# A change to a kernel

A Trainium2 kernel in Tile. Each change is traced through the code before it is run; then its result is given, and at the end why.

## The inputs

From the reference program:

~~~python
D_MODEL = 1024
BATCH = 1
SEQ = 512
DEPTH = 2
HEAD_DIM = 64
EPS = 1e-6
LRU_WIDTH = D_MODEL // 2
LRU_BLOCKS = 8
LRU_BLOCK = LRU_WIDTH // LRU_BLOCKS
LRU_CONV = 4
LRU_C = 8.0
SB_HEADS = 8
SB_WIDTH = SB_HEADS * HEAD_DIM
Q_BLOCK = 128
N_EVEN_SPLITS = 5
SWA_HEADS = D_MODEL // HEAD_DIM
SWA_KV_HEADS = 4
SWA_GROUP = SWA_HEADS // SWA_KV_HEADS
WINDOW = 128
D_FF = 2816
FFN_CONV = 3
N_EVEN = (DEPTH + 1) // 2
N_ODD = DEPTH // 2
N_MIXERS = 2
N_A = (DEPTH + 1) // 2
N_B = DEPTH // 2
N_SUB = 3
FFN_RES = 0.5
MLA_HEADS = 16
Q_LORA = 384
KV_LORA = 256
QK_NOPE = 64
QK_ROPE = 32
V_HEAD = 64
ROPE_THETA = 10000.0
DIL_GROUPS = ((128, 1), (512, 4), (2048, 16))
N_GROUPS = 3
DIL_HEADS = 16
DIL_HEAD_DIM = 64
DIL_BLOCK = 128
DIL_WIDTH = DIL_HEADS * DIL_HEAD_DIM
N_BUCKETS = 32
MAX_DISTANCE = 2048
_drawn_inputs = setup_inputs
def setup_inputs(seed=0):
    out = dict(first_inputs(seed))
    for name, value in second_inputs(seed + 1).items():
        if name != "x":
            out[name + "_2"] = value
    return out
def setup_inputs(seed=0):
    import zlib
    import numpy as np
    out = dict(_drawn_inputs(seed))
    spreads = {}
    factors = {'norm_mix_g': 8.0,
     'norm_ffn_g': 6.512,
     'ev_conv_b': 3.673,
     'ev_ba': 8.0,
     'ev_bx': 8.0,
     'ev_qn_g': 8.0,
     'ev_kn_g': 8.0,
     'od_qn_g': 8.0,
     'od_kn_g': 8.0,
     'od_sinks': 60.288,
     'ffn_conv_b': 8.0,
     'mla_q_norm_2': 64.0,
     'mla_kv_norm_2': 26.176,
     'norm_pre_2': 8.0,
     'norm_post_2': 8.0,
     'b_mod_2': 8.0,
     'ffn_w_gate_2': 3.416,
     'ffn_w_up_2': 3.176,
     'ffn_w_down_2': 3.186,
     'mla_w_in_2': 3.182,
     'mla_w_q_up_2': 3.504,
     'mla_w_kv_up_2': 3.199,
     'mla_w_o_2': 3.22,
     'dil_w_in_2': 3.238,
     'dil_w_o_2': 3.248,
     'rel_bias_2': 36.19}
    for name, (base, spread) in spreads.items():
        noise = np.random.default_rng([zlib.crc32(name.encode()), seed]).standard_normal(out[name].shape)
        drawn = base * np.exp(spread * noise) if base else spread * noise
        out[name] = __import__('jax').numpy.asarray(drawn.astype(out[name].dtype))
    for name, factor in factors.items():
        out[name] = (out[name] * factor).astype(out[name].dtype)
    return out
~~~

## The kernel

This version passes the check below. Parts that the changes do not touch are left out, as marked.

~~~python
from contextlib import ExitStack
import numpy as np
import concourse.bass as bass
import concourse.tile as tile
from concourse import mybir
F32 = mybir.dt.float32
F32R = mybir.dt.float32r
I32 = mybir.dt.int32
AF = mybir.ActivationFunctionType
ALU = mybir.AluOpType
PSUM = bass.MemoryType.PSUM
DRAM = bass.MemoryType.DRAM
SEQ, D, FF = 512, 1024, 2816
NB = D // 128
NFF = FF // 128
FF_PARTS = ((0, 6), (6, 4), (10, 6), (16, 6))
EPS = 1e-6
NEG = -1e30
ADA_LAG = 3
FIFTH_AFTER = 3
AHEAD = {2: 4, 8: 2}
SPREAD = {0: (4, 6)}
END_AFTER = dict(ffn=(0, 1, 2, 4), mixer=(0, 1, 2, 4, 5))
HALVES = (slice(0, 256), slice(256, 512))
FULL = slice(0, 512)
SLOTS = dict(h=16, y=9, o=12, v=8, t=12)
BANKS = dict(A=3, B=2, C=2, D=1)
NRAW = 3
NHL = 4
F1 = ("ffn_w_gate", "ffn_w_up", "ffn_w_down")
F2 = ("ffn_w_gate_2", "ffn_w_up_2", "ffn_w_down_2")
FIFTH = [(0, 4, 0, 128, "tt"), (4, 4, 0, 128, "tt"), (0, NB, 128, 128)]
LATER = [(0, NB, 0, 128), (0, 4, 128, 128, "tt"), (4, 4, 128, 128, "tt")]
WIDE = [(0, 4, 0, 256), (4, 4, 0, 256)]
HEAD_G = ("ev_qn_g", "ev_kn_g", "od_qn_g", "od_kn_g")
def tok_block(t):
    return lambda z: z[:, t * 128:(t + 1) * 128]
def tok_mod4(c):
    return lambda z: z.rearrange("p (m c) -> p c m", c=4)[:, c, :]
class Net:
    def __init__(self, ctx, tc, a):
        self.tc, self.nc, self.a = tc, tc.nc, a
        pool = lambda name, **k: ctx.enter_context(tc.tile_pool(name=name, bufs=1, **k))
        self.const, self.S, self.W, self.small = pool("const"), pool("s"), pool("w"), pool("small")
        self.psp = pool("psp", space=PSUM)
        self.dram = pool("dram", space=DRAM)
        self.queue, self.work = [], []
        self.n_dma = self.n_work = self.n_used = self.n_ring = 0
        self.raw, self.parts = {}, {}
        self.mod, self.gs, self.pg = {}, {}, {}
        self.flip = 0
        self.hold = True
        self.later_work = None
        self.last_silu = None
    def s(self, tag, name, dt=F32):
        return self.S.tile([128, 512], dt, tag=tag, name=name, bufs=SLOTS[tag])
    def s1(self, name, bufs, n=256):
        return self.S.tile([128, n], F32, tag=name, name=name, bufs=bufs)
    def tiny(self, tag, n, bufs=2, dt=F32):
        return self.small.tile([128, n], dt, tag=tag, name=tag, bufs=bufs)
    def ps(self, tag):
        return self.psp.tile([128, 512], F32, tag=tag, name="ps" + tag, bufs=BANKS[tag])
    def act(self, out, in_, func=AF.Copy, **k):
        return self.nc.scalar.activation(out=out, in_=in_, func=func, **k)
    def stt(self, out, in0, scalar, in1, op0=ALU.mult, op1=ALU.mult):
        self.nc.vector.scalar_tensor_tensor(out=out, in0=in0, scalar=scalar, in1=in1, op0=op0, op1=op1)
    def tt(self, out, in0, in1, op=ALU.mult, eng=None):
        (eng or self.nc.vector).tensor_tensor(out=out, in0=in0, in1=in1, op=op)
    def ts(self, out, in0, s1, s2=None, op0=ALU.mult, op1=None):
        k = {} if op1 is None else dict(op1=op1)
        self.nc.vector.tensor_scalar(out=out, in0=in0, scalar1=s1, scalar2=s2, op0=op0, **k)
    def copy(self, out, in_):
        self.nc.vector.tensor_copy(out=out, in_=in_)
    def mm(self, out, lhsT, rhs, start=True, stop=True, **k):
        self.nc.tensor.matmul(out=out, lhsT=lhsT, rhs=rhs, start=start, stop=stop, **k)
    def mm3(self, out, w, a, start, stop):
        self.mm(out, w[0], a[0], start, False)
        self.mm(out, w[0], a[1], False, False)
        self.mm(out, w[1], a[0], False, stop)
    def split(self, hi, lo, src):
        self.act(hi, src)
        self.tt(lo, src, hi, ALU.subtract)
    def hsplit(self, tag, src):
        hi, lo = self.s(tag, "hi", F32R), self.s(tag, "lo", F32R)
        self.split(hi, lo, src)
        return hi, lo
    def table(self, name, after=None):
        ins = self.nc.scalar.preload_act_table_set(name)
        self.after(ins, after)
        return ins
    def after(self, ins, prev):
        if prev is not None:
            self.tc.add_manual_dep(ins.ins, prev.ins.name, mybir.DependencyInfo(
                mybir.DependencyClass.NoSync, mybir.DependencyReason.DATA), reason="order")
    def plan_w(self, name, idx, k0, kt, c0, n, split=None, parts=None, use=True):
        ap = self.a[name]
        for i in idx:
            ap = ap[i]
        ap = ap.rearrange("(j p) n -> p j n", p=128)[:, k0:k0 + kt, c0:c0 + n]
        parts = parts or [(0, kt, c, 128) for c in range(0, n, 128)]
        self.queue.append(dict(ap=ap, kt=kt, n=n, split=split, parts=parts))
        i = len(self.queue) - 1
        if use:
            self.use(*[(i, p) for p in range(len(parts))])
        return i
    def use(self, *pieces):
        self.work += pieces
    def plan_vec(self, sub, vec):
        out = []
        src = self.ada_src[sub].rearrange("(j p) n -> p j n", p=128)
        for h in range(2):
            c0 = (self.ada_col[sub] + vec) * D + h * 512
            out += [dict(ap=src[:, 4 * m:4 * m + 4, c0:c0 + 512], kt=4, n=512, ada=(sub, vec, h, m)) for m in range(2)]
        return out
# ... lines 115 to 129 left out
    def _dma(self, i):
        c = self.queue[i]
        t = self.W.tile([128, 2048], F32, tag="raw", name="raw", bufs=NRAW)
        v = t[:, :c["kt"] * c["n"]].rearrange("p (k n) -> p k n", k=c["kt"])
        self.nc.sync.dma_start(out=v, in_=c["ap"])
        self.raw[i] = v
    def _piece(self, i, part):
        c = self.queue[i]
        raw = self.raw[i]
        if part is None:
            if "first" in c:
                self._first(raw, *c["first"])
# ... lines 142 to 144 left out
        if self.in_ring(i, part):
            hi = self.W.tile([128, 1024], F32R, tag="whi", name="whi", bufs=NHL)
            lo = self.W.tile([128, 1024], F32R, tag="wlo", name="wlo", bufs=NHL)
# ... lines 148 to 158 left out
    def in_ring(self, i, part):
        p = self.queue[i].get("parts")
        return part is not None and (self.queue[i]["split"] is not None or len(p[part]) == 4)
    def _ahead(self, n_hl=NHL):
        while self.n_work < len(self.work):
            i, part = self.work[self.n_work]
            ring = self.in_ring(i, part)
            slot = part is not None and not ring
            if ring and self.n_ring >= self.n_used + n_hl or part is not None and n_hl == 0 or slot and self.hold:
                break
            while self.n_dma < min(len(self.queue), i + NRAW):
# ... lines 170 to 175 left out
    def piece(self):
        key = self.order.pop(0)
        self.n_used += self.in_ring(*key)
        self._ahead()
        return self.parts.pop(key)
    def start(self):
        self.order = [w for w in self.work if w[1] is not None]
        self._ahead(0)
    def _ada(self, raw, sub, vec, h, m):
        self.ada_due(m == 0)
        sc = self.silu_c[0 if sub < 4 else 1]
        if m == 0:
            self.ada_acc = self.s1("ada", 1, 512)
        acc = self.ada_acc
        for k in range(4):
            i = 4 * m + k
            if i == 0:
                self.ts(acc, raw[:, 0, :], sc[:, :1])
            else:
                self.stt(acc, raw[:, k, :], sc[:, i:i + 1], acc, ALU.mult, ALU.add)
        if m:
            self.later_work = (self.n_work + ADA_LAG, lambda: self._ada_sum(acc, sub, vec, h))
    def ada_due(self, now=False):
        if self.later_work and (now or self.n_work >= self.later_work[0]):
            f, self.later_work = self.later_work[1], None
            f()
    def _ada_sum(self, acc, sub, vec, h):
        ps = self.ps("C")
        for g in range(4):
            self.mm(ps[32 * g:32 * g + 32, :128], self.ones[:, :32], acc[:, g * 128:(g + 1) * 128])
        row = self.small.tile([128, 128], F32, tag="adarow", name="adarow", bufs=1)
        self.copy(row, ps[:, :128])
        self.mm(ps[:, 128:256].rearrange("p (r g) -> p r g", g=4), row,
                self.ident.rearrange("p (g r) -> p r g", g=4))
        col = ps[:, 128:132]
        if sub not in self.mod:
# ... lines 212 to 218 left out
        if vec == 1:
            self.scaled_gain(sub)
        if vec == 2 and sub >= 4:
            g = self.tiny("pg", 8, bufs=3)
            c0 = self.colbase["norm_post_2"] + (sub - 4) * 8
            self.stt(g, md[:, 16:24], 1.0 if (sub - 4) % 3 == 1 else 0.5, self.cols[:, c0:c0 + 8])
            self.pg[sub] = g
    def plan_first(self, sub):
        src = self.ada_src[sub].rearrange("(j p) n -> p j n", p=128)
        c0 = self.ada_col[sub] * D
        for k in range(NB):
            ap = src[:, k, c0:c0 + 2 * D].rearrange("p (g n) -> p g n", g=4)
            self.queue.append(dict(ap=ap, kt=4, n=512, first=(sub, k)))
            self.work.append((len(self.queue) - 1, None))
    def _first(self, raw, sub, k):
        sc = self.silu_c[0 if sub < 4 else 1]
        if k == 0:
            self.first_sc = self.s("y", "first_sc").rearrange("p (k m) -> p k m", k=16)
            self.copy(self.first_sc[:, :8, :], sc.unsqueeze(2).to_broadcast([128, 8, 32]))
            self.first_ps = self.ps("D")
        ps = self.first_ps
# ... lines 240 to 243 left out
        row, out = self.s("y", "first_row"), self.ps("B")
        self.copy(row, ps)
        for i in range(4):
            sl = slice(i * 128, (i + 1) * 128)
            self.mm(out[:, sl].rearrange("p (r g) -> p r g", g=4), row[:, sl],
                    self.ident.rearrange("p (g r) -> p r g", g=4))
        md = self.mod[sub] = self.tiny("mod", 24, bufs=4)
        b0 = self.colbase["ada_b" if sub < 4 else "b_mod_2"] + self.ada_bias[sub]
# ... lines 252 to 254 left out
    def scaled_gain(self, sub):
        g = self.gs[sub] = self.tiny("gs", 8, bufs=3)
        self.stt(g, self.mod[sub][:, 8:16], 1.0, self.norm_g(sub), ALU.add, ALU.mult)
    def norm_g(self, sub):
        if sub < 4:
            c0 = self.colbase["norm_ffn_g" if sub % 2 else "norm_mix_g"] + sub // 2 * 8
        else:
            c0 = self.colbase["norm_pre_2"] + (sub - 4) * 8
        return self.cols[:, c0:c0 + 8]
    def col(self, name, i=0):
        c = self.colbase[name] + i
        return self.cols[:, c:c + 1]
    def cload(self, tag, name, n=512):
        t = self.s(tag, name)
        self.nc.scalar.dma_start(out=t[:, :n], in_=self.a[name])
        return t
    def setup(self):
        nc, a, cn = self.nc, self.a, self.const
        self.ident = cn.tile([128, 128], F32, name="ident")
# ... lines 274 to 281 left out
        self.cols = cn.tile([128, n], F32, name="cols")
        stage = [self.s("t", "stage") for _ in range((n + 127) // 128)]
        for k, (name, r) in enumerate(vecs):
# ... lines 285 to 296 left out
            if k == 1:
                nc.scalar.dma_start(out=self.ident, in_=a["k_ident"])
        for name in HEAD_G:
            i, o = divmod(self.colbase[name], 128)
            nc.gpsimd.dma_start(out=stage[i][o:o + 1, :128].rearrange("p (h d) -> p h d", h=2),
                                in_=a[name].unsqueeze(1).to_broadcast([1, 2, 64]))
        for name in ("blk2", "rev"):
            t = cn.tile([128, 128], F32, name=name)
            nc.gpsimd.dma_start(out=t, in_=a["k_" + name])
            setattr(self, name, t)
        self.ones = cn.tile([128, 128], F32, name="ones")
        nc.vector.memset(self.ones, 1.0)
        self.stage = stage
        self.columns(0)
        silu = cn.tile([128, 16], F32, name="silu_c")
        self.act(silu, self.cols[:, :16], AF.Silu)
        self.silu_c = [silu[:, :8], silu[:, 8:]]
        self.ada_src, self.ada_col, self.ada_bias = {}, {}, {}
        for sub in range(10):
            if sub < 4:
                self.ada_src[sub], self.ada_col[sub] = a["ada_w"][sub // 2], 3 * (sub % 2)
                self.ada_bias[sub] = sub * 24
            else:
                self.ada_src[sub], self.ada_col[sub] = a["w_mod_2"][(sub - 4) // 3], 3 * ((sub - 4) % 3)
                self.ada_bias[sub] = (sub - 4) * 24
    def columns(self, i):
        r = min(128, self.cols.shape[1] - 128 * i)
        ps = self.ps("C")
        self.nc.tensor.transpose(out=ps[:, :r], in_=self.stage[i][:r, :128], identity=self.ident[:r, :r])
        self.copy(self.cols[:, 128 * i:128 * i + r], ps[:, :r])
    def load_x(self):
        self.x = [self.const.tile([128, 512], F32, name=f"x{j}") for j in range(NB)]
        self.new_acc()
        for t in range(4):
            xin = [self.s("o", "xin"), self.s("o", "xin")]
            for g in range(2):
                self.nc.sync.dma_start(out=xin[g], in_=self.a["x"][0, t * 128:(t + 1) * 128, g * 512:(g + 1) * 512])
            for g in range(2):
                ps = self.ps("A")
                for i in range(4):
                    self.nc.tensor.transpose(out=ps[:, i * 128:(i + 1) * 128], in_=xin[g][:, i * 128:(i + 1) * 128],
                                             identity=self.ident)
                for i in range(4):
                    j = g * 4 + i
                    src, dst = ps[:, i * 128:(i + 1) * 128], self.x[j][:, t * 128:(t + 1) * 128]
                    if i % 2:
                        self.act(dst, src)
                    else:
                        self.copy(dst, src)
            if t % 2:
                for j in range(NB):
                    self.add_square(t // 2, self.x[j][:, HALVES[t // 2]])
    def store_x(self, half):
        for t in (2 * half, 2 * half + 1):
            for g in range(2):
                ps = self.ps("BC"[g])
                for i in range(4):
                    j = g * 4 + i
                    self.nc.tensor.transpose(out=ps[:, i * 128:(i + 1) * 128],
                                             in_=self.x[j][:, t * 128:(t + 1) * 128], identity=self.ident)
                o = self.s("t", "xout")
                if g:
                    self.act(o, ps)
                else:
                    self.copy(o, ps)
                self.nc.sync.dma_start(out=self.a["out"][0, t * 128:(t + 1) * 128, g * 512:(g + 1) * 512], in_=o)
    def new_acc(self):
        self.acc = [None, None]
    def add_square(self, half, src, bank=None):
        first = self.acc[half] is None
        if bank:
            sq = self.s1("sq", 3)
            self.act(sq, src, AF.Square)
            if first:
                self.acc[half] = self.ps(bank)
            self.sum_features(self.acc[half], sq, first)
        elif first:
            self.acc[half] = self.s1(f"acc{half}", 1)
            self.act(self.acc[half], src, AF.Square)
        else:
            sq = self.s1("sq", 3)
            self.act(sq, src, AF.Square)
            self.tt(self.acc[half], self.acc[half], sq, ALU.add)
    def sum_features(self, ps, sq, first):
        for t in range(2):
            sl = slice(t * 128, (t + 1) * 128)
            self.mm(ps[:, sl], sq[:, sl], self.ones, first and t == 0, True, skip_group_check=True)
    def rstd(self, acc, n=D):
        ps = acc
        if acc.shape[-1] == 256:
            ps = self.ps("C")
            self.sum_features(ps, acc, True)
        m, y, w = self.tiny("rm", 2), self.tiny("ry", 2), self.tiny("rw", 2)
        self.ts(m, ps[:, 0:256:128], 1.0 / n, EPS, ALU.mult, ALU.add)
        self.ts(y.bitcast(I32), m.bitcast(I32), 1, None, ALU.logical_shift_right)
        self.ts(y.bitcast(I32), y.bitcast(I32), -1, 0x5F3759DF, ALU.mult, ALU.add)
        for _ in range(3):
            self.stt(w, m, -0.5, y)
            self.tt(w, w, y)
            self.stt(y, w, 1.5, y, ALU.add, ALU.mult)
        for t in range(2):
            d = self.s1("diag", 2, 128)
            self.ts(d, self.ident, y[:, t:t + 1])
            self.mm(ps[:, 256 + t * 128:256 + (t + 1) * 128], self.ones, d, False, True, skip_group_check=True)
        return ps[:, 256:512]
    def modulate(self, sub, half, rb=None):
        if half == 0:
            self.h = ([self.s("h", f"hh{j}", F32R) for j in range(NB)], [self.s("h", f"hl{j}", F32R) for j in range(NB)])
        gs, md, sl = self.gs[sub], self.mod[sub], HALVES[half]
        rb = self.rstd(self.acc[half]) if rb is None else rb
        for j in range(NB):
            u = self.s1("u", 3)
            hh, hl = self.h[0][j][:, sl], self.h[1][j][:, sl]
            self.stt(u, self.x[j][:, sl], gs[:, j:j + 1], rb)
            self.act(hh, u, AF.Identity, bias=md[:, j:j + 1])
            self.stt(hl, u, md[:, j:j + 1], hh, ALU.add, ALU.subtract)
    def proj(self, out, w, acts, kts=range(NB), sl=FULL):
        for i, k in enumerate(kts):
            self.mm3(out[:, sl], (w[0][:, i, :], w[1][:, i, :]), (acts[0][k][:, sl], acts[1][k][:, sl]),
                     i == 0, i == len(kts) - 1)
    def proj_pieces(self, out, pieces, acts, sl):
        ks = [(k0 + i, w[0][:, i, :], w[1][:, i, :]) for k0, w in pieces for i in range(w[0].shape[1])]
        for n, (k, wh, wl) in enumerate(ks):
            self.mm3(out[:, sl], (wh, wl), (acts[0][k][:, sl], acts[1][k][:, sl]), n == 0, n == len(ks) - 1)
    def fifth(self):
        return [(0, self.piece()), (4, self.piece())]
    def proj_halves(self, outs, acts):
        ws = [self.fifth() if i == 4 else [(0, self.piece())] for i in range(len(outs))]
        for sl in HALVES:
            for out, w in zip(outs, ws):
                self.proj_pieces(out, w, acts, sl)
    def proj_next(self, tag, acts, kts=range(NB)):
        w = self.piece()
        ps = self.ps(tag)
        self.proj(ps, w, acts, kts)
        return ps
    def value_half(self, p, ws, acts, tb, tag, ptag):
        kts = [(k0 + i, w[0][:, i, :], w[1][:, i, :]) for k0, w in ws for i in range(w[0].shape[1])]
        ps = self.ps(ptag)
        for i in range(2):
            cut = tb(2 * p + i)
            o = ps[:, i * 256:(i + 1) * 256]
            for n, (k, wh, wl) in enumerate(kts):
                h, l = cut(acts[0][k]), cut(acts[1][k])
                self.mm(o, h, wh, n == 0, False)
                self.mm(o, h, wl, False, False)
# ... lines 443 to 446 left out
    def values_from(self, ws, acts, tb=tok_block, tag="v", ptag="A"):
        return [v for p in range(2) for v in self.value_half(p, ws, acts, tb, tag, ptag)]
    def values(self, acts, tb=tok_block, tag="v", ptag="A"):
        w0 = self.piece()
        w1 = self.piece()
        return self.values_from([(0, w0), (4, w1)], acts, tb, tag, ptag)
    def pair_and_values(self, acts, then=None):
# ... lines 454 to 457 left out
        for p, sl in enumerate(HALVES):
            for i in range(2):
                self.proj(outs[i], w[i], acts, sl=sl)
            if p and then:
                then(outs[0])
            v += self.value_half(p, [(0, w[2]), (4, w[3])], acts, tok_block, "v", "B")
            if p and then:
                then(outs[1])
            self.proj_pieces(outs[2], w5, acts, sl)
        return outs, v
    def plan_out(self, name, idx, k0, kt):
        for c in range(4):
            self.plan_w(name, idx, k0, kt, c * 256, 256)
    def plan_wide(self, name, idx, k0, kt):
        n = 1024 // kt
        for c in range(0, D, n):
            self.plan_w(name, idx, k0, kt, c, n, parts=[(0, kt, 0, n)])
    def plan_last(self, name, idx, k0, kt, tags=["vt"] * NB):
        if kt in (4, NB):
            self.plan_wide(name, idx, k0, 4)
            k0 += 4
        if kt == 4:
            return
        for c in range(4):
            self.plan_w(name, idx, k0, 4, c * 256, 256,
                        parts=[(0, 4, i * 128, 128, tags[2 * c + i]) for i in range(2)])
        if kt < NB:
            self.plan_wide(name, idx, k0 + 4, kt - 4)
    def plan_mixer_out(self, sub, name):
        k0 = AHEAD.get(sub, 0)
        if k0:
            self.plan_wide(name, (0,), 0, k0)
        self.plan_last(name, (0,), k0, NB - k0, ["tt"] * 4 + ["to"] * 4)
    def wide_pieces(self, kt):
        m = NB // kt
        for q in range(kt):
            w = self.piece()
            for i in range(m):
                sl = slice(i * 128, (i + 1) * 128)
                yield w[0][:, :, sl], w[1][:, :, sl]
    def last_pieces(self, kt):
        out = [[] for _ in range(NB)]
        if kt in (4, NB):
            for o, w in zip(out, self.wide_pieces(4)):
                o.append((0, w))
        if kt == 4:
            return out
        for o in out:
            o.append((4 if kt == NB else 0, self.piece()))
        if kt < NB:
            for o, w in zip(out, self.wide_pieces(kt - 4)):
                o.append((4, w))
        return out
    def out_part(self, sub, acts, kts, mode, nxt=None, ws=None):
        if mode in ("first", "mid"):
            for j, w in enumerate(ws or (self.piece() for _ in range(NB))):
                ps = self.ps("A")
                self.proj(ps, w, acts, kts)
                self.finish_block(sub, j, ps, FULL, mode)
            return
        self.ada_due(True)
        self.new_acc()
        ws = self.last_pieces(len(kts))
        self.hold = True
        ends = [self.end_half(sub, half, nxt) for half in range(2)]
        for half in range(2):
            sl = HALVES[half]
            for j in range(NB):
                ps = self.ps("A")
                ks = [(k0 + i, w[0][:, i, :], w[1][:, i, :]) for k0, w in ws[j] for i in range(w[0].shape[1])]
                for n, (i, wh, wl) in enumerate(ks):
                    k = kts[i]
                    self.mm3(ps[:, sl], (wh, wl), (acts[0][k][:, sl], acts[1][k][:, sl]), n == 0, n == len(ks) - 1)
                self.finish_block(sub, j, ps, sl, mode)
                if half and j in END_AFTER["mixer" if mode == "only" else "ffn"]:
                    next(ends[0], None)
                if half and j == FIFTH_AFTER:
                    self.hold = False
                    self._ahead()
                    self.hold = True
        for end in ends:
            for _ in end:
                pass
    def finish_block(self, sub, j, ps, sl, mode):
        last = mode in ("last", "only")
        if sub < 4:
            x = self.x[j][:, sl]
            self.stt(x, ps[:, sl], self.mod[sub][:, 16 + j:17 + j], x, ALU.mult, ALU.add)
            if last:
                self.add_square(sl.start // 256, x)
            return
        y = self.y[j][:, sl]
        if mode in ("first", "only"):
            self.act(y, ps[:, sl])
        else:
            self.tt(y, ps[:, sl], y, ALU.add)
        if last:
            self.add_square(sl.start // 256, y)
    def end_half(self, sub, half, nxt):
        sl = HALVES[half]
        if sub >= 4:
            rb = self.rstd(self.acc[half])
            self.acc[half] = None
            yield
            for j in range(NB):
                u = self.s1("u", 3)
                x = self.x[j][:, sl]
                self.stt(u, self.y[j][:, sl], self.pg[sub][:, j:j + 1], rb)
                self.tt(x, x, u, ALU.add, self.nc.gpsimd if j % 2 else None)
                if nxt is not None:
                    self.add_square(half, x, "C")
                if j == 3:
                    yield
            yield
        if nxt is None:
            self.store_x(half)
            return
        rb = self.rstd(self.acc[half])
        yield
        self.modulate(nxt, half, rb)
    def out_splits(self, sub, o):
        for t in o:
            k = len(self.outs[0])
            tags = "hh" if k < AHEAD.get(sub, 0) else "vy"
            hi, lo = (self.s(tag, n, F32R) for tag, n in zip(tags, ("hi", "lo")))
            self.split(hi, lo, t)
            self.outs[0].append(hi)
            self.outs[1].append(lo)
    def mixer_out_first(self, sub, o):
        self.outs = ([], [])
        if sub >= 4:
            self.y = [self.s("o", f"y{j}") for j in range(NB)]
        n = AHEAD.get(sub, 0)
        if n:
            self.out_splits(sub, o[:n])
            self.out_part(sub, self.outs, range(n), "first", ws=self.wide_pieces(n))
    def mixer_out(self, sub, o, nxt):
        n = AHEAD.get(sub, 0)
        self.out_splits(sub, o[n:])
        self.hold = False
        self.out_part(sub, self.outs, range(n, NB), "last" if n else "only", nxt=nxt)
    def plan_ffn(self, names, idx):
        for k0, kt in FF_PARTS:
            for c in range(k0, k0 + kt, 2):
                parts = FIFTH if c == 2 else None
                g = self.plan_w(names[0], idx, 0, NB, c * 128, 256, parts=parts, use=False)
                u = self.plan_w(names[1], idx, 0, NB, c * 128, 256, use=False)
                if c == 2:
                    self.use((g, 0), (g, 1), (u, 0), (g, 2), (u, 1))
                else:
                    self.use((g, 0), (u, 0), (g, 1), (u, 1))
            (self.plan_last if k0 + kt == NFF else self.plan_out)(names[2], idx, k0, kt)
    def ffn(self, sub, nxt, conv=None):
        self.hold = False
        if sub >= 4:
            self.y = [self.s("y", f"y{j}") for j in range(NB)]
        for k0, kt in FF_PARTS:
            hid = ([], [])
            for b in range(k0, k0 + kt):
# ... lines 617 to 625 left out
                s = self.s("t", "act")
                if conv is None:
                    self.last_silu = self.act(s, psg, AF.Silu)
                else:
                    cw = lambda t: self.col("ffn_conv_w", conv * 66 + t * NFF + b)
                    self.act(s, psg, AF.Identity, scale=cw(2), bias=self.col("ffn_conv_b", conv * NFF + b))
                    self.stt(s[:, 1:], psg[:, :511], cw(1), s[:, 1:], ALU.mult, ALU.add)
                    self.stt(s[:, 2:], psg[:, :510], cw(0), s[:, 2:], ALU.mult, ALU.add)
                    self.last_silu = self.act(s, s, AF.Silu)
                self.tt(s, s, psu)
                hi, lo = self.hsplit("o", s)
                hid[0].append(hi)
                hid[1].append(lo)
            self.out_part(sub, hid, range(kt), "first" if k0 == 0 else "last" if k0 + kt == NFF else "mid", nxt=nxt)
    def rsqrt(self, m, y, w, ss, n):
        self.ts(m, ss, 1.0 / n, EPS, ALU.mult, ALU.add)
        self.act(y, m, AF.Ln)
        self.act(y, y, AF.Exp, scale=-0.5)
        self.stt(w, m, -0.5, y)
        self.tt(w, w, y)
        self.stt(y, w, 1.5, y, ALU.add, ALU.mult)
    def head_rstd(self, ps):
        sq = self.s("t", "hsq")
        self.act(sq, ps, AF.Square)
        ss = self.ps("C")
        self.mm(ss, self.blk2, sq)
        m, y, w = self.s("t", "rsm"), self.s("t", "rsy"), self.s("t", "rsw")
        self.rsqrt(m, y, w, ss, 64)
        return y
    def kz_tiles(self, tag):
        out = []
        for e in range(2):
            t = self.s(tag, "kz")
            self.nc.gpsimd.memset(t[64 * (1 - e):64 * (1 - e) + 64, :], 0.0)
            out.append(t)
        return out
    def transpose4(self, blocks, perm=None, tag="t"):
        ps, t, n = self.ps("C"), self.s(tag, "pt"), 128 * len(blocks)
        for i, b in enumerate(blocks):
            self.nc.tensor.transpose(out=ps[:, i * 128:(i + 1) * 128], in_=b,
                                     identity=self.ident if perm is None else perm)
        self.flip ^= 1
        if self.flip:
            self.act(t[:, :n], ps[:, :n])
        else:
            self.copy(t[:, :n], ps[:, :n])
        return t
    def add_max(self, out, ps, bias, m):
        self.nc.vector.tensor_tensor_reduce(out=out, in0=ps, in1=bias, scale=1.0, scalar=-3e38, op0=ALU.add,
                                            op1=ALU.max, accum_out=m)
    def plan_even(self):
# ... lines 677 to 688 left out
    def lru_rate(self):
        lam = self.cols[:, self.colbase["ev_lam"]:self.colbase["ev_lam"] + 4]
        e, t, s2, p = (self.tiny(f"lr{i}", 4, 1) for i in range(4))
        self.act(e, lam, AF.Abs)
        self.act(e, e, AF.Exp, scale=-1.0)
        self.ts(t, e, 2.0, None, ALU.add)
        self.nc.vector.reciprocal(out=t, in_=t)
# ... lines 696 to 701 left out
        self.tt(p, p, t)
        self.ts(e, lam, -1.0, 0.0, ALU.mult, ALU.max)
        self.stt(p, p, 2.0, e, ALU.mult, ALU.add)
        self.ts(p, p, -8.0)
        return p
    def even(self, sub, nxt):
        nc, a = self.nc, self.a
        c = self.s("v", "consts")
# ... lines 710 to 725 left out
        for b in range(4):
            ps = outs[b]
            cw = lambda t: self.col("ev_conv_w", t * 4 + b)
            x = self.s("o", "xc")
            self.act(x, ps, AF.Identity, scale=cw(3), bias=self.col("ev_conv_b", b))
            for sh in (1, 2, 3):
                self.stt(x[:, sh:], ps[:, :512 - sh], cw(3 - sh), x[:, sh:], ALU.mult, ALU.add)
            xc.append(x)
        gates = []
        for b in range(4):
            for e, bias in ((0, "ev_ba"), (1, "ev_bx")):
                ps = self.ps("B")
                self.mm(ps, bd[e][:, b, :], xc[b])
                t = self.s("t", "gate")
                last = self.act(t, ps, AF.Sigmoid, bias=self.col(bias, b))
                gates.append(t)
        th, ra = [], []
        for b in range(4):
            t = self.s("t", "th")
            last = self.act(t, gates[2 * b], AF.Tanh, scale=cl[:, b:b + 1])
            th.append(t)
        le = self.table("natural_log_exp_and_others", last)
        for b in range(4):
            t = self.s("o", "a")
            last = self.act(t, gates[2 * b], AF.Exp, scale=cl[:, b:b + 1])
            self.after(last, le)
            ra.append(t)
        sq = self.table("sqrt_and_others", last)
        o = [None] * 8
        for b in range(4):
            m, r, i = gates[2 * b], th[b], gates[2 * b + 1]
            self.act(m, ra[b], AF.Square)
            self.stt(r, m, 1.0, r, ALU.add, ALU.mult)
            self.tt(i, i, xc[b])
            last = self.act(r, r, AF.Sqrt, scale=-1.0)
            self.after(last, sq)
            self.tt(i, i, r)
            h = o[b] = self.s("y", "hr")
            nc.vector.tensor_tensor_scan(out=h, data0=ra[b], data1=i, initial=0.0, op0=ALU.mult, op1=ALU.add)
        v = [self.values(self.h), None]
        for b in range(4):
            ps = self.proj_next("A", self.h)
            g = self.s("o", "gelu")
            ins = self.act(g, ps, AF.Gelu_apprx_tanh)
            self.after(ins, last)
            self.tt(o[b], o[b], g)
        g8 = self.tiny("g8", 1, 1)
        self.ts(g8, self.col("ev_qn_g"), 0.125)
        self.table("natural_log_exp_and_others", ins)
        def q_keys():
            ps = self.proj_next("C", self.h)
            q = self.s("o", "q")
            self.stt(q, ps, g8, self.head_rstd(ps))
            return q
        def k_keys():
            ps = self.proj_next("C", self.h)
            y = self.head_rstd(ps)
            ks = self.kz_tiles("o")
            for e in range(2):
                sl = slice(64 * e, 64 * e + 64)
                self.stt(ks[e][sl], ps[sl], self.col("ev_kn_g")[sl], y[sl])
            return ks
        cur = (q_keys(), k_keys())
# ... lines 789 to 795 left out
        self.mixer_out_first(sub, [])
        self.mixer_out(sub, o, nxt)
    def stick_logits(self, q, kz):
        za0, zb0, za1, zb1, zc = (self.ps(t) for t in "AABBA")
# ... lines 800 to 802 left out
        for e in range(2):
            for kb in (0, 1, 3, 2):
                i, c0, n = where[e][kb]
                self.mm(banks[i][:, c0:c0 + n], kz[e][:, kb * 128:(kb + 1) * 128], q[:, kb * 128:],
                        start=(kb in (0, 1)) or (kb == 2 and e == 0), skip_group_check=True)
        one = (lambda u: u[:, :128]), [[1, 128]]
        ends = (lambda u: u.rearrange("p (b c) -> p b c", c=128)[:, 0:4:3, :]), [[0, 2], [1, 128]]
# ... lines 810 to 812 left out
        for z, (sel, pat) in zip(banks, diag):
            t = self.s("o", "sp")
            self.act(t, z, AF.Abs)
            self.act(t, t, AF.Exp, scale=-1.0)
            self.act(t, t, AF.Ln, bias=1.0)
            self.stt(t, z, 0.0, t, ALU.max, ALU.add)
            self.nc.gpsimd.affine_select(out=sel(t), in_=sel(t), pattern=pat, base=0, channel_multiplier=-1,
                                         compare_op=ALU.is_gt, fill=0.0)
# ... lines 821 to 841 left out
        yb = self.ps("D")
# ... lines 843 to 851 left out
    def window_scores(self, q, kz, bias, rq=None, sink=None, stats=None):
# ... lines 853 to 855 left out
        def cuts(n):
            k0 = 0 if n else 128
            return [(slice(e * 256 + k0, (e + 1) * 256), slice(2 * n + e, 2 * n + e + 1)) for e in range(2)]
        def exps(n):
            for sl, i in cuts(n):
                self.act(st[n][:, sl], st[n][:, sl], AF.Exp, bias=nm[:, i], scale=1.0 if rq is None else rq[:, i],
                         accum_out=sm[:, i])
        for n in range(4):
# ... lines 864 to 871 left out
            c = slice(2 * n, 2 * n + 2)
            if n % 2 and rq is not None:
                c = slice(2 * n - 2, 2 * n + 2)
                self.tt(m[:, c], m[:, c], rq[:, c])
                self.tt(by(m[:, c]), by(m[:, c]), sink.unsqueeze(1).to_broadcast([128, 2, 2]), ALU.max)
            if n % 2 or rq is None:
                self.ts(nm[:, c], m[:, c], -1.0)
                for i in range(n - 1 if rq is not None else n, n + 1):
                    exps(i)
        if sink is None:
            self.copy(stats[0], by(m))
            self.copy(stats[1], by(sm))
            return st
        es = self.tiny("wes", 8, 3)
# ... lines 886 to 893 left out
    def window_out(self, st, v, v0, perm=None):
        po = self.ps("D")
        for n in range(4):
            parts = (0, 1) if n else (1,)
            bl = [(e, pr) for pr in parts for e in range(2)]
            pt = self.transpose4([st[n][:, e * 256 + pr * 128:e * 256 + pr * 128 + 128] for e, pr in bl], perm)
            for i, (e, pr) in enumerate(bl):
                self.mm(po[64 * e:64 * e + 64, n * 128:(n + 1) * 128], v[n - 1 + pr][:, v0[e]:v0[e] + 64],
                        pt[:, i * 128:(i + 1) * 128], start=pr == parts[0], stop=pr == 1)
        return po
    def plan_odd(self):
        for c in (1024, 1280, 0, 256, 512, 768):
            self.plan_w("od_w_in", (0,), 0, NB, c, 256, parts={1280: WIDE, 0: FIFTH}.get(c))
        self.plan_mixer_out(2, "od_w_out")
    def odd(self, sub, nxt):
        nc, a = self.nc, self.a
        mask = self.cload("v", "k_band", 256)
        sk = self.tiny("sinks", 16, 1)
        nc.scalar.dma_start(out=sk, in_=bass.AP(a["od_sinks"].tensor, 0, [[0, 128], [1, 16]]))
        g8 = self.tiny("g8", 1, 1)
        self.ts(g8, self.col("od_qn_g"), 0.125)
        self.table("natural_log_exp_and_others", self.last_silu)
        kz = []
        def keys(ps):
            kn = self.s("t", "kn")
            self.stt(kn, ps, self.col("od_kn_g"), self.head_rstd(ps))
            for g in range(2):
                ks = self.kz_tiles("o")
                for e in range(2):
                    src, dst = kn[64 * g:64 * g + 64], ks[e][64 * e:64 * e + 64]
                    if e == g:
                        self.copy(dst, src)
                    else:
                        nc.gpsimd.dma_start(out=dst, in_=src)
                kz.append(ks)
        outs, v = self.pair_and_values(self.h, keys)
        def query(ps=None):
            ps = ps or self.proj_next("A", self.h)
            q, sq, ss = self.s("o", "q"), self.s("t", "hsq"), self.ps("C")
            self.act(sq, ps, AF.Square)
            self.act(q, ps, scale=g8)
            for n in range(4):
                self.mm(ss[:, n * 128:(n + 1) * 128], sq[:, n * 128:(n + 1) * 128], self.blk2)
            m, y, w = (self.tiny(n, 8, 3) for n in ("qm", "qy", "qw"))
            self.rsqrt(m, y, w, ss[:, ::64], 64)
            return q, y
        o, st, q = [], {}, {0: query(outs[2])}
        q[1] = query()
        for j in range(NB + 1):
# ... lines 943 to 949 left out
            if j:
# ... lines 951 to 953 left out
                o.append(y)
        self.mixer_out(sub, o, nxt)
    def plan_mla(self):
        for c, n in ((384, 256), (0, 256), (256, 128), (544, 128)):
            self.plan_w("mla_w_in_2", (0,), 0, NB, c, n, parts=FIFTH[:2] if c == 256 else None)
        for qd in range(4):
            kv = self.plan_w("mla_w_kv_up_2", (0,), 0, 2, qd * 512, 512, split=self.split_kv_up, parts=[0, 1])
            q = self.plan_w("mla_w_q_up_2", (0,), 0, 3, qd * 384, 384, split=self.split_q_up, parts=[0, 1], use=False)
            self.use((q, 0), (q, 1))
        self.plan_mixer_out(5, "mla_w_o_2")
    def split_q_up(self, raw, hi, lo, part):
        rv = raw.rearrange("p k (h c) -> p k h c", h=4)
        hv = hi[:, :768].rearrange("p (k n) -> p k n", k=3)
        lv = lo[:, :768].rearrange("p (k n) -> p k n", k=3)
        for e, moves in ((0, ((0, 0, 96), (80, 96, 16), (64, 112, 16))),
                         (1, ((64, 0, 32), (80, 32, 16), (64, 48, 16), (0, 64, 64)))):
            for src, dst, n in moves:
                c = 128 * e + dst
                self.split(hv[:, :, c:c + n], lv[:, :, c:c + n], rv[:, :, 2 * part + e, src:src + n])
        return hv, lv
    def split_kv_up(self, raw, hi, lo, part):
        hv, lv = hi[:, :512], lo[:, :512]
        v4 = lambda t: t.rearrange("p (k h c) -> p k h c", k=2, h=4)
        self.split(v4(hv), v4(lv), raw.rearrange("p k (h t c) -> p k t h c", h=4, t=2)[:, :, part])
        return hv.rearrange("p (k n) -> p k n", k=2), lv.rearrange("p (k n) -> p k n", k=2)
    def latent_norm(self, lat, gain, n):
        acc = [None, None]
        for half in range(2):
            self.new_acc()
            for t in lat:
                self.add_square(half, t[:, HALVES[half]])
            acc[half] = self.acc[half]
        out = ([], [])
        for _ in lat:
            out[0].append(self.s("o", "lath", F32R))
            out[1].append(self.s("o", "latl", F32R))
        for half in range(2):
            sl = HALVES[half]
            rb = self.rstd(acc[half], n)
            for i, t in enumerate(lat):
                u = self.s1("u", 3)
                self.stt(u, t[:, sl], self.col(gain, i), rb)
                self.split(out[0][i][:, sl], out[1][i][:, sl], u)
        return out
    def mla(self, sub, nxt):
        tabs = [self.cload("v", "k_cse"), self.cload("v", "k_cso")]
        mask = self.cload("o", "k_causal")
# ... lines 1001 to 1022 left out
        def keys_values(qd):
            w = self.piece()
            kf = []
            for pr in range(2):
                ps = self.ps("A")
                self.proj(ps, cut(w, 128 * pr), ckv, range(2))
                for e in range(2):
                    t = self.s("h", "kf")
                    own, oth = slice(64 * e, 64 * e + 64), slice(64 - 64 * e, 128 - 64 * e)
                    self.act(t[own], ps[own])
                    self.copy(t[oth], krp[oth])
                    kf.append(t)
            kv[qd] = (kf, self.values_from([(0, self.piece())], ckv))
        def queries():
            w = self.piece()
            out = []
            for e in range(2):
                ps = self.ps("A")
                self.proj(ps, cut(w, 128 * e), cq, range(3))
                t = self.s("h", "q")
                self.tt(t, ps, tabs[e])
                out.append(t)
            return out
# ... lines 1046 to 1058 left out
                po = self.ps("D")
# ... lines 1060 to 1070 left out
        self.mixer_out_first(sub, [])
        self.mixer_out(sub, o, nxt)
    def causal_scores(self, q, k, mask):
        m, sm = self.tiny("cm", 8, 4), self.tiny("csum", 8, 4)
# ... lines 1075 to 1087 left out
    def causal_transposed(self, st):
        blk = lambda n, kb: st[n][:, kb * 128:(kb + 1) * 128]
        ta = self.transpose4([blk(n, 0) for n in range(4)], tag="h")
        tb = self.transpose4([blk(1, 1), blk(2, 1), blk(3, 1), blk(3, 3)], tag="h")
        tc = self.transpose4([blk(2, 2), blk(3, 2)], tag="h")
        return {0: (ta, 0), 1: (tb, 0), 3: (tb, 384), 2: (tc, 0)}
# ... lines 1094 to 1112 left out
    def dil_bias(self):
# ... lines 1114 to 1118 left out
        self.bias_dram = self.dram.tile([48, 1024], F32, name="biasvec")
        for i in range(2):
            oh = self.cload("t", f"k_oh{i}")
            ps = self.ps("C")
# ... lines 1123 to 1126 left out
    def bias_tile(self, g, h, out):
        ap = self.bias_dram
        off = (16 * g + h) * 1024 + (0, 384, 640)[g]
        self.nc.scalar.dma_start(out=out, in_=bass.AP(ap.tensor, ap.offset + off, [[1, 128], [1, out.shape[-1]]]))
    def dil_query(self, ps, g, tag):
        t = self.s(tag, "q")
        src = ps.rearrange("p (m c) -> p c m", c=4) if g else ps.rearrange("p (n i) -> p n i", i=128)
        self.act(t.rearrange("p (n i) -> p n i", i=128)[:, :, ::-1], src, scale=0.125)
        return t
    def dil_keys(self, ps, g, tag):
        ks = self.kz_tiles(tag)
        for e in range(2):
            sl = slice(64 * e, 64 * e + 64)
            dst, src = ks[e][sl], ps[sl]
            if g:
                dst, src = dst.rearrange("p (c m) -> p c m", c=4), src.rearrange("p (m c) -> p c m", c=4)
            if e:
                self.act(dst, src)
            else:
                self.copy(dst, src)
        return ks
    def dilated(self, sub, nxt):
        st0 = self.tiny("st0", 128, 1)
        st0v = st0.rearrange("p (n t h) -> p n t h", n=4, t=2)
        v, qk, bias, ahead = {}, {}, {}, []
        def load0(j):
            bias[j] = self.s("v", "bias0")
            for e in range(2):
                self.bias_tile(0, 2 * j + e, bias[j][:, e * 256:(e + 1) * 256])
        def project0(j):
# ... lines 1157 to 1165 left out
            qk[j] = self.dil_query(outs[0], 0, "o"), self.dil_keys(outs[1], 0, "o")
            if j % 2 == 0 and j:
                v[j // 2] = self.values(self.h)
        u0, st = [], {}
# ... lines 1170 to 1184 left out
        def project12(j):
            if j % 2 == 0:
                v[j // 2] = [self.values(self.h, tok_mod4) for _ in range(2)]
            out = []
            for g in (1, 2):
                q = self.dil_query(self.proj_next("A", self.h), g, "o")
                out.append((q, self.dil_keys(self.proj_next("A", self.h), g, "o")))
            qk[j] = out
        project12(0)
        ps = self.ps("C")
        sel = self.ident.rearrange("p (i c) -> p c i", c=4)
        for c in range(4):
            for n in range(4):
# ... lines 1198 to 1202 left out
        for n in range(4):
            q0 = 32 * (3 - n)
            self.copy(sv[q0:q0 + 32], pv[q0:q0 + 32, :, n])
        s0 = st0p.rearrange("p (c t h) -> p t h c", c=4, t=2)
        w = {}
        for j in range(NB + 1):
# ... lines 1209 to 1214 left out
            if j:
                self.dil_out(j - 1, w.pop(j - 1), v[(j - 1) // 2], u0[j - 1])
        self.mixer_out(sub, u0, nxt)
    def dil_scores(self, j, qk, s0):
        nc = self.nc
# ... lines 1220 to 1223 left out
        for g in range(2):
            q, kz = qk[g]
            for e in range(2):
                bt = self.s1("bias12", 4, 128)
                self.bias_tile(1 + g, 2 * j + e, bt)
                ps, s = self.ps("B"), self.s("t", "sc")
# ... lines 1230 to 1258 left out
        lw = self.s("t", "lw")
        self.copy(lw.rearrange("p (c e d) -> p c e d", c=4, e=2),
                  w0.rearrange("p (e c) -> p c e", e=2).unsqueeze(3).to_broadcast([128, 4, 2, 64]))
        return sc, lw
    def dil_out(self, j, w, v, u0):
        sc, lw = w
        pw = self.ps("C")
# ... lines 1266 to 1270 left out
        po = self.ps("D")
# ... lines 1272 to 1280 left out
def body(tc, a, subs=range(10)):
    subs = list(subs)
    with ExitStack() as ctx:
# ... lines 1284 to 1289 left out
        n.load_x()
        rb = [n.rstd(acc) for acc in n.acc]
        n.start()
        n.modulate(subs[0], 0, rb[0])
# ... lines 1294 to 1298 left out
        for i, sub in enumerate(subs):
            run(n, sub, subs[i + 1] if i + 1 < len(subs) else None)
def plan(n, subs):
# ... lines 1302 to 1309 left out
    for i, sub in enumerate(subs):
# ... lines 1311 to 1321 left out
        else:
            n.plan_ffn(F2, ((sub - 4) // 3, 0 if (sub - 4) % 3 == 0 else 1))
        for nxt in subs[i + 1:i + (3 if sub not in (0, 2, 5) else 2)]:
            if nxt not in done and (nxt == subs[i + 1] or subs[i + 1] in (2, 5)):
                extra = extra + [c for v in (0, 1, 2) for c in n.plan_vec(nxt, v)]
                done.add(nxt)
        n.spread(extra, q0, w0, *SPREAD.get(sub, (6, 10)))
        extra = []
def run(n, sub, nxt):
    if sub == 0:
        n.even(sub, nxt)
    elif sub == 2:
        n.odd(sub, nxt)
    elif sub == 5:
        n.mla(sub, nxt)
    elif sub == 8:
        n.dilated(sub, nxt)
    else:
        n.ffn(sub, nxt, conv=sub // 2 if sub < 4 else None)
def buckets(dist):
    f = np.float32
    d = np.maximum(dist, 1).astype(f)
    large = 16 + (np.log(d / f(16)) / f(np.log(2048 / 16)) * f(16)).astype(np.int32)
    return np.where(dist < 16, dist, np.minimum(large, 31))
def constants():
# ... lines 1347 to 1363 left out
    scale = 96.0 ** -0.5
# ... lines 1365 to 1367 left out
    k["k_c4"] = np.tile(c2, (4, 1)).astype(f)
    k["k_s4"] = np.tile(s2, (4, 1)).astype(f)
# ... lines 1370 to 1387 left out
def kernel(**inputs):
# ... lines 1389 to 1392 left out
    for name, value in {**inputs, **constants()}.items():
        v = np.ascontiguousarray(value)
        arrays[f"in_{name}_dram"] = v
        aps[name] = nc.dram_tensor(f"in_{name}_dram", v.shape, mybir.dt.from_np(v.dtype), kind="ExternalInput").ap()
    aps["out"] = nc.dram_tensor("out_0_dram", (1, SEQ, D), F32, kind="ExternalOutput").ap()
# ... lines 1398 to 1402 left out
~~~

## The check

Each version is built for the chip and then run in the instruction-level simulator with its race detector on. The run must end, and the outputs must be finite and agree with the reference within bounds. A version can fail by a data race, a semaphore race, a deadlock, NaN or inf, wrong values, a read of memory that it has not written, or a refusal by the build. The simulator fills memory that was never written with NaN and refuses most reads of bytes that still belong to an earlier tile. Tile gives a tile its slot at its first write; tiles of one tag take their slots in the order in which the code first writes them, while other ready work may be reordered; a deadlock over slots is found when the kernel is built.

## Change 1, to the kernel above

~~~diff
--- before.py
+++ after.py
@@ -44,6 +44,7 @@
         self.const, self.S, self.W, self.small = pool("const"), pool("s"), pool("w"), pool("small")
         self.psp = pool("psp", space=PSUM)
         self.dram = pool("dram", space=DRAM)
+        self.xt, self.yt = [], {}
         self.queue, self.work = [], []
         self.n_dma = self.n_work = self.n_used = self.n_ring = 0
         self.raw, self.parts = {}, {}
@@ -346,6 +347,19 @@
             if t % 2:
                 for j in range(NB):
                     self.add_square(t // 2, self.x[j][:, HALVES[t // 2]])
+    def x_by_token(self):
+        for t in range(4):
+            self.xt.append([])
+            for g in range(2):
+                ps, o = self.ps("BC"[g]), self.s("h", "xt")
+                for i in range(4):
+                    self.nc.tensor.transpose(out=ps[:, i * 128:(i + 1) * 128],
+                                             in_=self.x[4 * g + i][:, t * 128:(t + 1) * 128], identity=self.ident)
+                if g:
+                    self.act(o, ps)
+                else:
+                    self.copy(o, ps)
+                self.xt[t].append(o)
     def store_x(self, half):
         for t in (2 * half, 2 * half + 1):
             for g in range(2):
@@ -381,10 +395,10 @@
         for t in range(2):
             sl = slice(t * 128, (t + 1) * 128)
             self.mm(ps[:, sl], sq[:, sl], self.ones, first and t == 0, True, skip_group_check=True)
-    def rstd(self, acc, n=D):
+    def token_rstd(self, acc, n=D, bank="C"):
         ps = acc
         if acc.shape[-1] == 256:
-            ps = self.ps("C")
+            ps = self.ps(bank)
             self.sum_features(ps, acc, True)
         m, y, w = self.tiny("rm", 2), self.tiny("ry", 2), self.tiny("rw", 2)
         self.ts(m, ps[:, 0:256:128], 1.0 / n, EPS, ALU.mult, ALU.add)
@@ -394,6 +408,9 @@
             self.stt(w, m, -0.5, y)
             self.tt(w, w, y)
             self.stt(y, w, 1.5, y, ALU.add, ALU.mult)
+        return ps, y
+    def rstd(self, acc, n=D):
+        ps, y = self.token_rstd(acc, n)
         for t in range(2):
             d = self.s1("diag", 2, 128)
             self.ts(d, self.ident, y[:, t:t + 1])
@@ -517,6 +534,8 @@
             return
         self.ada_due(True)
         self.new_acc()
+        if nxt is None and sub >= 4:
+            self.x_by_token()
         ws = self.last_pieces(len(kts))
         self.hold = True
         ends = [self.end_half(sub, half, nxt) for half in range(2)]
@@ -553,8 +572,25 @@
             self.tt(y, ps[:, sl], y, ALU.add)
         if last:
             self.add_square(sl.start // 256, y)
+        if last and self.xt:
+            u = self.s1("u", 3)
+            self.act(u, y, scale=self.pg[sub][:, j:j + 1])
+            if j % 4 == 0:
+                self.yt[j // 4] = [self.ps("BC"[j // 4]) for _ in range(2)]
+            for t in range(2):
+                self.nc.tensor.transpose(out=self.yt[j // 4][t][:, j % 4 * 128:(j % 4 + 1) * 128],
+                                         in_=u[:, t * 128:(t + 1) * 128], identity=self.ident)
     def end_half(self, sub, half, nxt):
         sl = HALVES[half]
+        if self.xt:
+            _, r = self.token_rstd(self.acc[half], bank="D")
+            yield
+            for t in range(2):
+                for g in range(2):
+                    o, n = self.xt[2 * half + t][g], 2 * half + t
+                    self.stt(o, self.yt[g][t], r[:, t:t + 1], o, ALU.mult, ALU.add)
+                    self.nc.sync.dma_start(out=self.a["out"][0, n * 128:(n + 1) * 128, g * 512:(g + 1) * 512], in_=o)
+            return
         if sub >= 4:
             rb = self.rstd(self.acc[half])
             self.acc[half] = None
~~~

### Trace

1. The diff, hunk by hunk.
- `__init__`: adds `self.xt = []` and `self.yt = {}`.
- `x_by_token`: new. For t=0..3 and g=0,1 it takes a PSUM tile of tag B (g=0) or C (g=1) and an SBUF tile of tag "h", makes four 128x128 transposes of `self.x`, copies them out and stores the tile in `self.xt[t][g]`.
- `rstd` is cut in two: `token_rstd(acc, n, bank)` returns `ps, y`; `rstd` calls it and keeps the diagonal matmuls.
- `out_part`: calls `x_by_token()` when `nxt is None and sub >= 4`, before `last_pieces`.
- `finish_block`: when `last and self.xt`, scales y into tag "u" ([128,256]) and transposes it into `self.yt[j // 4][t]`, with new B or C tiles at j=0 and j=4.
- `end_half`: new branch on `self.xt`: `token_rstd(..., bank="D")`, a yield, four `stt` from `self.yt[g][t]`, four DMAs, return.

2. When is the branch live? `body` passes `nxt=None` only for the final sub, which is 9 with `subs=range(10)`. `run` sends 9 to `ffn`. The parts are (0,6), (6,4), (10,6), (16,6), so the first three calls have mode "first" or "mid" and return before the new line. The fourth has 16+6=22=NFF, mode "last", and calls `x_by_token` once. Subs 0 to 8 see an empty `self.xt`, so they keep the old paths.

3. Does the split of `rstd` alter older callers? The default bank is "C", and the ops up to the third `stt(y, ...)` are the same; `rstd` then uses the returned `ps` and `y` in the same loop. Nothing differs there.

4. Tag "h" slots: 16, all taken by `self.h` (8 hh and 8 hl, from `modulate` for sub 9). Eight xt tiles need eight of them back. The gate and up projections of blocks 16..21 are the last readers of `self.h`, and they are written before `out_part` of that part. The "mid"/"last" projections read `hid` (tag "o"). So the hh releases do not depend on anything after `x_by_token`. F32R and F32 both have 4 bytes, so the slot size is 512*4 = 2048 bytes either way. Some ffn lines are left out, but the printed lines show no later "h" tile in this sub. No cycle appears.

5. PSUM use in `x_by_token`: B has 2 slots, C has 2. t=0: B, C; t=1: B, C; t=2 reuses the first of each, after its copy to SBUF. Each tile is read by `act` or `copy` soon after its four transposes, and each transpose fills 128 columns of a 512-column fp32 bank, so the full-width copy reads 4*128 = 512 written columns. ScalarE and VectorE may read PSUM. This closes.

6. Contents of xt: x is [feature, token]. The transpose of `self.x[4*g+i][:, t*128:...]` puts tokens on partitions and features at i*128. That agrees with the output rows t*128.. and columns g*512... The x residual is not changed in sub 9 before the end: for `sub >= 4`, `finish_block` writes only y. The value is current.

7. `finish_block` operands: y is `self.y[j][:, sl]`, 256 wide; u is [128,256]; `scale=self.pg[sub][:, j:j+1]` is a per-partition [128,1] operand, which the Trainium skill's ScalarE page says scale may be. At this point y has its final sum, since the `tt(y, ps, y, ADD)` is above. `self.pg[9]` comes from `_ada_sum` with vec 2; `ada_due(True)` runs at the head of the last part. Its piece schedule is in left-out lines and is not judged here.

8. The order of tiles in `self.yt`, by hand. Half 0:
- j=0: `self.yt[0] = [B0, B1]`; transposes to columns 0:128.
- j=1..3: columns 128:256, 256:384, 384:512.
- j=4: `self.yt[1] = [C0, C1]`; j=5..7 fill the rest.
All four banks of B and C now hold half 0's result. No `next(ends[0])` has run, as the condition is `if half and j in END_AFTER[...]`.

9. Half 1, j=0. `finish_block` runs first: `if j % 4 == 0: self.yt[j // 4] = [self.ps("BC"[j // 4]) for _ in range(2)]`. So `self.yt[0]` becomes two new tiles B2, B3. Who read the old B0 and B1 before that? The only reader of `self.yt` is the `stt` in `end_half`, and the generator has not started. Then `next(ends[0], None)` runs, j=0 being in (0, 1, 2, 4): it emits `token_rstd(self.acc[0], bank="D")` and stops at the yield.

10. Could this be a deadlock, B2 needing B0's slot while B0 waits for its reader? B0 has no reader left in the program: the name was replaced. Its last accessor is the j=3 transpose of half 0, so its slot is released after that, and B2 gets it. There is no cycle over slots.

11. Half 1, j=1. `finish_block` transposes into B2 and B3, columns 128:256. Then the second `next(ends[0])` resumes. It evaluates `self.yt[g][t]` now, not when the generator was made:
- t=0, g=0: `stt(o, self.yt[0][0], r[:, 0:1], o)`, with `self.yt[0][0]` = B2. In the program's order B2 has columns 0:256 written (j=0,1 of half 1). Columns 256:512 have no write yet; those for j=2,3 come later.
- t=0, g=1: `self.yt[1][0]` = C0, half 0's tile, complete.
- t=1, g=0: B3, same as B2.
- t=1, g=1: C1, complete.
Does a slice limit the read? None is present; `o` is [128,512], so all 512 columns are read.

12. What are the bytes at columns 256:512 of B2? That slot was B0's or B1's, so they hold half 0's blocks j=2,3, belonging to an earlier tile. Reordering cannot help: the transposes of j=2,3 are written after the `stt`, hence dependency tracking puts them behind this read. The read therefore touches bytes its tile never wrote, on every schedule. Were it let through, rows 0:256 of the output would also get half 1's y at features 0:256, so wrong values lie behind it.

13. Remaining places. C at half 1, j=4: C0 and C1 were read by the `stt` at j=1, so the new C tiles get slots. `ends[1]` runs after the loops and reads B2, B3 and the new C tiles, all full by then. Bank D: one slot; `token_rstd` of half 0 ends its use once m is computed, so half 1 can take it. `sum_features` and the strided read `ps[:, 0:256:128]` are as before. The `stt` has one PSUM tensor input and one SBUF input, which the engine permits. In place `o` over `o` is elementwise. `r[:, t:t+1]` has tokens on partitions, matching the transposed tiles.

14. Weighing. The only fault found is the replaced `self.yt[0]`: half 1's `finish_block` at j=0 rebinds it before half 0's end reads it at j=1. The first thing met is a read of PSUM columns 256:512 that the new tile has not written and that hold an earlier tile's data. It is certain, and comes before any comparison of outputs. The forecast is a refused read, with wrong values as the fallback.

Verdict before the run: it reads memory that it has not written, or goes out of bounds (chance of passing: 3 in 100).

### Result

The version read memory that it had not written, or went out of bounds.

~~~text
RuntimeError: Attempt to read data for psum tensor psB_31265 (id: 1236) accessed memory that's potentially conflicting with
  - psB_31046 (line 63, 
~~~

## Trying a fix

Steps 9, 11 and 12 found it: the message's psB_31265 (id 1236) is the rebound tile being read, psB_31046 the earlier one; the text is cut after it. Half 0's end must be written before half 1's first `finish_block`; keying `self.yt` by half would leave reads behind the slot's reuse.

~~~diff
--- before.py
+++ after.py
@@ -548,4 +548,7 @@
                     k = kts[i]
                     self.mm3(ps[:, sl], (wh, wl), (acts[0][k][:, sl], acts[1][k][:, sl]), n == 0, n == len(ks) - 1)
+                if half and self.xt:
+                    for _ in ends[0]:
+                        pass
                 self.finish_block(sub, j, ps, sl, mode)
                 if half and j in END_AFTER["mixer" if mode == "only" else "ffn"]:
~~~

At half 1, j=0, the four `stt` calls now read B0, B1, C0 and C1, each with 512 written columns, before `self.yt` is replaced. `self.acc[0]` already holds all eight squares, and D serves `token_rstd`. Later `next(ends[0], None)` calls do nothing. New B tiles wait only on reads written earlier, so no slot cycle arises. The left-out lines and a fault hidden behind the refused read remain small risks. Chance of passing: 90 in 100.

The patched version passed the check.

The run confirms that finishing half 0's end before half 1's first `finish_block` removes the refused read, without a slot deadlock; the patched version was not run on a chip. "must be written before" is too strong. With keys by half, the j=1 read would name half 0's tiles and need no tile of half 1. Half 1's B transposes could then wait for it, or be written after it in the code. The patch cures the fault. It gives up the spread of half 0's end over half 1's trips j=0 and j=1.

## Why change 1 failed

The check's rule decides the case: most reads of bytes that still belong to an earlier tile are refused, and this `stt` read is one of them. `self.yt` is keyed by feature group, while `self.yt[g][t]` is looked up only when the generator resumes. Before the change `end_half` read `self.y[j][:, sl]`, whose slice names the half.

A chip would be harmed (not run): by the code, output rows 0:256 would take half 1's blocks 0 and 1 in features 0:256 and, in features 256:512, leftover PSUM data, likely half 0's blocks 2 and 3. The Trainium skill's PSUM page says that nothing resets PSUM data within a process, so the leftover bytes would be read as data.

The trace in hindsight. The forecast was right, and by the real cause. Steps 9 and 11 decided it, and both hold. The result settles step 10's doubt: the build found no slot cycle, since a run reached the read. Step 4 (slots of tag "h") and step 7 (`self.pg[9]`) rested partly on left-out lines. The patched version keeps both arrangements and passed. The fallback of wrong values in step 12 was not run. It is the same fault, and the patched version does not have it.

To carry over. When tiles are stored under a key and read later by a generator resumed inside a second loop pass, check that the key names the pass, or that the reads are written before the key is rebound. List the trip of each rebinding against the trip of each read. Where the tag's slots do not cover an overlap, check that the read of the old tile does not depend on the new tile that waits for its slot.
